# A change to a kernel

A Trainium2 kernel in Tile. Each change is traced through the code before it is run; then its result is given, and at the end why.

## The inputs

From the reference program:

~~~python
D_MODEL = 1024
BATCH = 1
SEQ = 1024
DEPTH = 2
CHUNK = 64
Q_BLOCK = 128
RMS_EPS = 1e-6
LN_EPS = 1e-5
ROPE_THETA = 500000.0
ROPE_FRACTION = 4
DIFF_HEADS = D_MODEL // 256
DIFF_HEAD_DIM = 64
DIFF_WIDTH = DIFF_HEADS * 2 * DIFF_HEAD_DIM
CONV_CHANNELS = D_MODEL - DIFF_WIDTH
CONV_WIDTH = 31
SSM_CHANNELS = D_MODEL // 4
SSM_GROUP = 16
SSM_GROUPS = SSM_CHANNELS // SSM_GROUP
SSM_STATE = 64
DT_MIN = 1e-3
DT_MAX = 1e-1
MLA_V_DIM = 128
MLA_HEADS = (D_MODEL - SSM_CHANNELS) // MLA_V_DIM
MLA_NOPE_DIM = 128
MLA_ROPE_DIM = 64
MLA_Q_RANK = D_MODEL // 4
MLA_KV_RANK = D_MODEL // 8
MLA_ROPE_THETA = 10000.0
D_FF = -(-8 * D_MODEL // (3 * 256)) * 256
EVEN_IN = 3 * DIFF_WIDTH + 2 * CONV_CHANNELS
ODD_IN = SSM_CHANNELS + MLA_Q_RANK + MLA_KV_RANK + MLA_ROPE_DIM
kernel_name = 'chunk_causal_hybrid_diffattn_conformer_s5_mla'
~~~

The reference program's inputs, by name, type and shape:

~~~text
x: float32 [1, 1024, 1024]
l0_mix_pre: float32 [1024]
l0_mix_post: float32 [1024]
l0_w_in: float32 [1024, 2560]
l0_lambda_q1: float32 [64]
l0_lambda_k1: float32 [64]
l0_lambda_q2: float32 [64]
l0_lambda_k2: float32 [64]
l0_subln: float32 [128]
l0_dw_w: float32 [31, 512]
l0_dw_b: float32 [512]
l0_conv_ln_g: float32 [512]
l0_conv_ln_b: float32 [512]
l0_w_out: float32 [1024, 1024]
l0_ffn_pre: float32 [1024]
l0_ffn_post: float32 [1024]
l0_w_gate: float32 [1024, 2816]
l0_w_up: float32 [1024, 2816]
l0_w_down: float32 [2816, 1024]
l1_mix_pre: float32 [1024]
l1_mix_post: float32 [1024]
l1_w_in: float32 [1024, 704]
l1_a_re: float32 [16, 64]
l1_a_im: float32 [16, 64]
l1_log_dt: float32 [16]
l1_b_re: float32 [16, 64, 16]
l1_b_im: float32 [16, 64, 16]
l1_c_re: float32 [16, 16, 64]
l1_c_im: float32 [16, 16, 64]
l1_d_skip: float32 [16, 16]
l1_w_glu: float32 [256, 256]
l1_b_glu: float32 [256]
l1_q_norm: float32 [256]
l1_w_uq: float32 [256, 1152]
l1_kv_norm: float32 [128]
l1_w_ukv: float32 [128, 1536]
l1_w_out: float32 [1024, 1024]
l1_ffn_pre: float32 [1024]
l1_ffn_post: float32 [1024]
l1_w_gate: float32 [1024, 2816]
l1_w_up: float32 [1024, 2816]
l1_w_down: float32 [2816, 1024]
~~~

## The kernel

This version passes the check below. Parts that the changes do not touch are left out, as marked.

~~~python
import math
from contextlib import ExitStack
import numpy as np
import concourse.bass as bass
import concourse.tile as tile
from concourse import mybir
from concourse.masks import make_identity
from concourse._compat import with_exitstack
F32 = mybir.dt.float32
F32R = mybir.dt.float32r
BF16 = mybir.dt.bfloat16
AF = mybir.ActivationFunctionType
# ... lines 13 to 16 left out
DRAM = bass.MemoryType.DRAM
P = 128
S = 1024
D = 1024
HALF = 512
NF = 22
ND = 8
RMS_EPS = 1e-6
LN_EPS = 1e-5
CW = 31
# ... lines 27 to 63 stand in the diff
        c = self.const
        self.ident = c.tile([P, P], F32, name="ident")
        make_identity(nc, self.ident)
        self.ones = c.tile([P, P], F32, name="ones")
        nc.gpsimd.memset(self.ones, 1.0)
        self.mhalf = c.tile([P, 1], F32, name="mhalf")
        nc.gpsimd.memset(self.mhalf, -0.5)
        self.tmp = ctx.enter_context(tc.tile_pool(name="tmp", bufs=4))
        self.small = ctx.enter_context(tc.tile_pool(name="small", bufs=4))
        self.h1 = io["o_h1"] if "o_h1" in io else self.dr.tile([S, D], F32, name="h1")
        self.h2 = io["o_h2"] if "o_h2" in io else self.dr.tile([S, D], F32, name="h2")
        self.h3 = io["o_h3"] if "o_h3" in io else self.dr.tile([S, D], F32, name="h3")
        self.part = self.dr.tile([S, D], F32, name="part")
    def ob(self, name):
        self.flip = not getattr(self, "flip", False)
        return self.pp.tile([P, HALF], F32, tag="o" if self.flip else "f", name=name, bufs=1)
    def col(self, ap, n, name):
# ... lines 81 to 93 stand in the diff
        nc = self.nc
        r = self.small.tile([P, 1], F32, tag="rstd", name="rstd")
        nc.gpsimd.tensor_scalar(r, ss, 1.0 / n, eps, op0=ALU.mult, op1=ALU.add)
        nc.gpsimd.tensor_tensor(r, r, self.mhalf, op=ALU.pow)
        return r
    def sumsq(self, a):
        ss = self.small.tile([P, 1], F32, tag="ss", name="ss")
        junk = self.tmp.tile([P, D], BF16, tag="t", name="junk")
        if len(a.shape) == 3:
# ... lines 103 to 116 left out
    def x_tiles(self, xp, n=2):
        return [xp.tile([P, 4, 2, HALF], F32R, tag="x", name="xt") for _ in range(n)]
    def xs(self, X, d, lo=0, hi=HALF):
        t = X[d // 4]
        return t[:, d % 4, 0, lo:hi], t[:, d % 4, 1, lo:hi]
    def proj_cm(self, ps, W, X):
        wh, wl = W
        for d in range(ND):
            c = slice(d * P, (d + 1) * P)
            self.mm3(ps, (wh[:, c], wl[:, c]), self.xs(X, d), d == 0, d == ND - 1)
# ... lines 127 to 129 left out
    def first_norm(self, x, X, pool):
        nc = self.nc
        rows = []
        for tb in range(8):
            r = pool.tile([P, D], F32, tag="nt", name="nt", bufs=5)
            nc.sync.dma_start(r, x[tb * P:(tb + 1) * P, :])
            rows.append(r)
# ... lines 137 to 140 left out
        for tb, r in enumerate(rows):
# ... lines 142 to 146 left out
    def sandwich(self, acc, tb, res, hout, gpost, gpre, r, eng):
        nc = self.nc
        v3 = lambda t: t.rearrange("p (k c) -> p k c", k=2) if len(t.shape) == 2 else t
# ... lines 150 to 156 left out
        if gpre is not None:
            rs = self.sumsq(r)
            nc.vector.scalar_tensor_tensor(acc, r, rs, v3(gpre), op0=ALU.mult, op1=ALU.mult)
    def to_T(self, xn, X, b):
        nc = self.nc
        for q in range(2):
# ... lines 163 to 166 left out
            hi = X[q][:, :, 0, b * P:(b + 1) * P]
            nc.scalar.copy(hi, tr)
            nc.vector.tensor_tensor(X[q][:, :, 1, b * P:(b + 1) * P], tr, hi.bitcast(F32), op=ALU.subtract)
    def conv(self, X, first, pool):
# ... lines 171 to 173 left out
        Y = self.yp.tile([P, 4, S], F32, tag="y", name="yconv")
        for cc in range(4):
            wa, wg = first if cc == 0 else [self.unit(io["w_in0"][2 * cc + k]) for k in range(2)]
            cu = pool.tile([P, CW - 1 + S], F32, tag="cu", name="cu", bufs=2)
# ... lines 178 to 202 left out
    def conv_norm(self, Y, hf):
# ... lines 204 to 206 left out
        s1 = self.tmp.tile([P, HALF], F32, tag="t", name="s1")
# ... lines 208 to 212 left out
        s2 = self.tmp.tile([P, HALF], F32, tag="t", name="s2")
        for c in range(4):
# ... lines 215 to 218 left out
            else:
                sq = self.tmp.tile([P, HALF], F32, tag="t", name="sq")
                nc.scalar.activation(sq, y, AF.Square)
                nc.gpsimd.tensor_tensor(s2, s2, sq, op=ALU.add)
        yield
        r = self.rstd_a(s2, 512, LN_EPS)
        yield
# ... lines 226 to 231 left out
        yield
# ... lines 233 to 244 left out
    def rstd_b(self, r, tag="tr"):
# ... lines 246 to 249 left out
        rs = self.tmp.tile([P, HALF], F32, tag="t", name="rsb")
        nc.scalar.copy(rs, rb)
        return rs
    def rope_cm(self, ps, cos, sin, pool, eng):
        nc = self.nc
        raw = pool.tile([P, HALF], F32, tag="rr", name="rr", bufs=2)
        nc.scalar.copy(raw, ps)
        sw = pool.tile([P, HALF], F32, tag="rw", name="rw", bufs=1)
        nc.sync.dma_start(sw[0:64, :], raw[64:128, :])
        nc.sync.dma_start(sw[64:128, :], raw[0:64, :])
        eng.tensor_tensor(raw, raw, cos, op=ALU.mult)
        eng.tensor_tensor(sw, sw, sin, op=ALU.mult)
        eng.tensor_tensor(raw, raw, sw, op=ALU.add)
        return raw
    def qk0(self, X, Yc, pool):
        nc, io = self.nc, self.io
        cos = pool.tile([P, S], F32, tag="cos", name="cos", bufs=1)
        sin = pool.tile([P, S], F32, tag="sin", name="sin", bufs=1)
        nc.sync.dma_start(cos, io["rope0"][0])
        nc.sync.dma_start(sin, io["rope0"][1])
        self.qk_s = [self.dr.tile([HALF, 2, S], F32, name=f"{n}_s") for n in "qk"]
        self.v_s = self.dr.tile([S, 2, HALF], F32, name="v_s")
        for w, ch in ((0, 1), (0, 2), (1, 1), (1, 2), (0, 3), (1, 3), (0, 0), (1, 0)):
            W = self.unit(io["w_in0"][8 + 4 * w + ch])
# ... lines 274 to 284 left out
    def v0(self, X, Wv, sp):
        nc = self.nc
        for tb in range(8):
            ps = self.ob("psv")
            b = tb % 4
            for d in range(ND):
                wh, wl = Wv[d // 2]
                c = slice((d % 2) * HALF, (d % 2) * HALF + HALF)
                self.mm3(ps, self.xs(X[tb // 4], d, b * P, (b + 1) * P), (wh[:, c], wl[:, c]), d == 0, d == ND - 1)
            hi = sp.tile([P, HALF], F32R, tag="vh", name="vh", bufs=2)
            nc.scalar.copy(hi, ps)
            nc.sync.dma_start(self.v_s[tb * P:(tb + 1) * P, 0, :], hi.bitcast(F32))
            lo = sp.tile([P, HALF], F32R, tag="vl", name="vl", bufs=1)
            nc.vector.tensor_tensor(lo, ps, hi.bitcast(F32), op=ALU.subtract)
            nc.sync.dma_start(self.v_s[tb * P:(tb + 1) * P, 1, :], lo.bitcast(F32))
# ... lines 300 to 319 left out
    def banks(self, n):
        r = []
        for b in range(0, n, HALF):
            w = min(HALF, n - b)
            r.append((b, max(w, 256)))
        return r
    def pv(self, hf, Wt, offs, V, pool):
# ... lines 327 to 329 left out
        for i in range(ni):
            j0 = max(0, i - 4 * hf)
            lo = min(j0 * P, 256)
# ... lines 333 to 337 left out
            if j0 * P > lo:
                nc.gpsimd.memset(pt[:, :, lo:j0 * P].bitcast(F32), 0.0)
            nc.scalar.copy(pt[:, 0, v], tr[:, v])
            nc.vector.tensor_tensor(pt[:, 1, v], tr[:, v], pt[:, 0, v].bitcast(F32), op=ALU.subtract)
            self.mm3(o[:, lo:HALF], (V[0][:, i, :], V[1][:, i, :]), (pt[:, 0, lo:HALF], pt[:, 1, lo:HALF]), i == 0, i == ni - 1)
        return o
    def slots(self, n):
        ring = iter(range(10 ** 6))
        def take(name):
            k = next(ring) % n
            p = next(p for top, p in self.rings if k < top)
            return p.tile([P, S], F32R, tag=f"b{k}", name=name, bufs=1)
        return take
    def head0_qk(self, h, take):
# ... lines 352 to 354 left out
        for c in range(2 * h, 2 * h + 2):
            m, hi, lo = take("bm"), take("bh"), take("bl")
            for t, src in ((m, (k[c][0], k[c][1])), (hi, (q[c][0],) * 2), (lo, (q[c][1],) * 2)):
                nc.sync.dma_start(t[0:64, :].bitcast(F32), src[0])
                nc.sync.dma_start(t[64:128, :].bitcast(F32), src[1])
            M.append(m)
            Q.append((hi, lo))
        return Q, M
    def head0_v(self, h, take):
        V = []
        for k in range(2):
            t = take("bv").rearrange("p (b e) -> p b e", b=8)
            self.nc.sync.dma_start(t.bitcast(F32), self.v_s[:, k, h * P:(h + 1) * P].rearrange("(b p) e -> p b e", p=P))
            V.append(t)
        return V
    def attn0(self, first, v0, take, wpool, mid, units, fill):
# ... lines 371 to 373 left out
        for h in range(4):
            for hf in range(2):
                st = self.sm0(h, hf, *cur[:2], wpool)
                if h == 0 and hf == 1:
                    v0()
                    pool = mid()
                    Y = self.yp.tile([P, 4, S], F32, tag="y", name="yattn")
# ... lines 381 to 386 left out
                if prev is not None:
                    o = self.pv0(prev, pool)
                if last is not None:
                    self.post0(*last, Y)
                if o is not None:
                    post = self.post0a(prev, o)
                prev = (*st, cur)
# ... lines 394 to 400 left out
    def sm0(self, h, hf, Q, M, pool):
# ... lines 402 to 406 left out
        for jj in range(4):
# ... lines 408 to 411 left out
            p1 = pool.tile([P, S], F32, tag="p1", name="p1", bufs=2)
            for c in range(2):
                ps = self.pp.tile([P, S], F32, tag="big", name="pss")
# ... lines 415 to 422 left out
            offs.append(off)
            off += n
        return h, hf, Wt, offs, sums
    def pv0(self, st, pool):
        h, hf, Wt, offs, sums, V = st
# ... lines 428 to 431 left out
    def post0a(self, st, o):
        nc = self.nc
        sums = st[4]
        sq = self.tmp.tile([P, HALF], F32, tag="t", name="osq")
# ... lines 436 to 438 left out
        return st, o, self.rstd_a(sq, P, s0)
    def post0(self, st, o, r, Y):
        h, hf = st[0], st[1]
        rs = self.rstd_b(r)
        self.nc.vector.scalar_tensor_tensor(Y[:, h, hf * HALF:(hf + 1) * HALF], o, self.sub8, rs, op0=ALU.mult, op1=ALU.mult)
    def w_out(self, Y, units, tb, pool, psum, jb=2):
# ... lines 445 to 450 left out
        for c in range(2):
            cs = slice(c * HALF, (c + 1) * HALF)
            ps = psum("psw")
            for k in range(n):
                wh, wl = units[k]
                self.mm3(ps, (jt[:, k, 0, :], jt[:, k, 1, :]), (wh[:, cs], wl[:, cs]), k == 0, k == n - 1)
            yield cs, ps
# ... lines 458 to 464 left out
    def w_out_last(self, Y, src, res, hout, gpost, gpre, G, pool, fin=None):
# ... lines 466 to 468 left out
        for tb in range(8):
# ... lines 470 to 474 left out
            done.append(a)
            if tb == 0 and fin is not None:
                fin()
            if tb >= 2:
                G.to_T(done[tb - 2], tb - 2)
            if tb == 6:
                G.pre(0, 0)
        G.pre(0, 1)
        G.to_T(done[6], 6)
        G.pre(1, 0)
        G.to_T(done[7], 7)
        G.pre(1, 1)
# ... lines 487 to 515 left out
    def reduce_angle(self, r, x, k):
        v = self.nc.vector
        v.tensor_scalar(k, x, 1.0 / (2 * math.pi), MAGIC, op0=ALU.mult, op1=ALU.add)
# ... lines 519 to 530 left out
    def s5_prep(self, pool):
# ... lines 532 to 537 left out
        sm = lambda n, sh=(P, 8): pool.tile(list(sh), F32, tag="p_" + n, name=n, bufs=1)
        big = lambda n: pool.tile([P, 2, 9 * 16], F32, tag="pbig", name=n, bufs=3)
        lam = sm("lam", (P, 3, 8))
        nc.sync.dma_start(lam, io["s5_lam"])
        bm = sm("bm", (P, 2, 8, 16))
        nc.sync.dma_start(bm, io["s5_b"])
        dsk = sm("dsk", (32, 8))
        nc.sync.dma_start(dsk, io["s5_d"])
        eye = sm("eye", (32, 16))
        nc.sync.dma_start(eye, io["s5_eye"])
# ... lines 548 to 575 stand in the diff
        v.tensor_copy(o3(ai), pi[:, :, 1:2])
        v.tensor_tensor(den, lr, lr, op=ALU.mult)
# ... lines 578 to 595 stand in the diff
        px = lambda t, g, n: t[:, g, 0:n].rearrange("p g (s o) -> p g s o", o=1).to_broadcast([P, 2, n, 16])
        hx = lambda t, g, n: t[:, g].rearrange("p g (o h) -> p g o h", o=1).to_broadcast([P, 2, n, 16])
        bz = sm("bz", (P, 2, 8, 32))
        v.memset(bz, 0.0)
# ... lines 600 to 626 stand in the diff
                for q in range(2):
                    for ri, xx in enumerate((xr, xi)):
                        nc.tensor.matmul(kp[:, q, :], bz[:, ri, 4 * ch + 2 * h + q, :], xx[:, q, 0:P], start=ri == 0, stop=ri == 1)
                nc.scalar.copy(K[:, q2], kp)
            g = slice(4 * ch, 4 * ch + 4)
            de = sm("de", (32, 4, 16))
            v.tensor_tensor(de, dsk[:, g].rearrange("p (g o) -> p g o", o=1).to_broadcast([32, 4, 16]), eye.rearrange("p (o h) -> p o h", o=1).to_broadcast([32, 4, 16]), op=ALU.mult)
            v.tensor_tensor(K[:, :, 0:16], K[:, :, 0:16], de, op=ALU.add)
            for s in range(8):
                for par in range(2):
                    sg = 7 - s
# ... lines 638 to 643 stand in the diff
            for h in range(2):
                q2 = slice(2 * h, 2 * h + 2)
                g = slice(4 * ch + 2 * h, 4 * ch + 2 * h + 2)
                w = lambda n: pool.tile([P, 2, P], F32, tag="pbig", name=n, bufs=3)
# ... lines 648 to 658 stand in the diff
        self.z_s = [self.dr.tile([P, 8, P], F32, name=f"z{c}_s") for c in range(2)]
        for ch in (1, 0):
            tl = lambda n, sh, b=1: pool.tile(list(sh), F32, tag=n, name=n, bufs=b)
            UT = tl("UT", (P, 8, P))
            nc.sync.dma_start(UT, self.u_s[ch].rearrange("s (h g) c -> (s h) g c", g=8))
            E = tl("E", (P, 4, 2, P))
            nc.sync.dma_start(E, self.E_s[ch])
            ph = tl("ph", (P, 3, 4, P))
            nc.sync.dma_start(ph, self.ph_s[ch])
            T = tl("T", (P, 4, 2, P))
# ... lines 669 to 707 left out
                    for ri in range(2):
                        nc.tensor.matmul(Y[:, q, par, :], C[:, ri, q, :], Xm[ri][:, q, par, :], start=False, stop=ri == 1)
            z = tl("C", (P, 8, P))
            nc.scalar.activation(z, Y.rearrange("p q r c -> p (q r) c"), AF.Gelu_apprx_tanh)
            nc.sync.dma_start(self.z_s[ch], z)
    def s5_glu(self, Y):
        nc, io = self.nc, self.io
        W = self.unit(io["w_glu"])
        bg = self.col(io["b_glu"], 2, "bglu")
        zt = []
# ... lines 718 to 726 stand in the diff
            for hf in range(2):
                cs = slice(hf * HALF, (hf + 1) * HALF)
                ps = self.pp.tile([P, HALF], F32, tag="f", name="psgl", bufs=1)
                for i in range(2):
                    c = slice((2 * j + i) * P, (2 * j + i + 1) * P)
                    hl = zt[i][1]
                    self.mm3(ps, (W[0][:, c], W[1][:, c]), (hl[0][:, cs], hl[1][:, cs]), i == 0, i == 1)
                out = Y[:, j, :].rearrange("p (c t) -> p t c", t=8)[:, 4 * hf:4 * hf + 4, :]
                nc.vector.tensor_scalar(out, ps.rearrange("p (t c) -> p t c", c=P), bg[:, j:j + 1], None, op0=ALU.add)
        nc.scalar.activation(Y[:, 0:2, :], Y[:, 0:2, :], AF.Sigmoid)
# ... lines 737 to 739 left out
    def mla_in(self, X, pool, sp, accB, x2a):
        nc, io = self.nc, self.io
        tab = self.yp.tile([P, 4, S], F32, tag="y", name="ropetab")
# ... lines 743 to 746 left out
        self.q1_s = self.dr.tile([768, S], F32, name="q1_s")
        self.k1_s = self.dr.tile([768, S], F32, name="k1_s")
        self.r1_s = self.dr.tile([512, S], F32, name="r1_s")
        self.v1_s = self.dr.tile([S, 768], F32, name="v1_s")
# ... lines 751 to 768 left out
        def c_mm(hf, chs):
            raws, sq = [], None
            for ch in chs:
# ... lines 772 to 775 left out
                q = self.tmp.tile([P, HALF], F32, tag="t", name="csq")
                nc.scalar.activation(q, ps, AF.Square)
                if sq is not None:
                    nc.gpsimd.tensor_tensor(q, q, sq, op=ALU.add)
                raws.append(r)
                sq = q
            return raws, sq
        def c_norm(hf, chs, raws, r4):
            rs = self.rstd_b(r4)
            for ch, r in zip(chs, raws):
# ... lines 786 to 792 left out
        for hf in range(2):
# ... lines 794 to 814 left out
            if hf == 0:
                x2a.close()
    def mla_proj(self, pool, sp, take):
        nc, io = self.nc, self.io
        U = [self.unit(io["w_mla"][k]) for k in range(4)]
        def cm(ps, unit, off, chs, hf):
            for n, ch in enumerate(chs):
# ... lines 822 to 840 left out
        def direct(unit, off, chs):
            h, l = take("bh"), take("bl")
            for hf in range(2):
                ps, _ = wide("psp")
# ... lines 845 to 864 left out
        for h in range(6):
# ... lines 866 to 870 left out
            if h == 0:
                pass
# ... lines 873 to 882 left out
    def attn1(self, Y0, mr, first, take, pool, units, fill):
        nc = self.nc
        Y1 = self.yp.tile([P, 4, S], F32, tag="y", name="yattn1")
        rs = [self.r1_s[i * P:(i + 1) * P, :].rearrange("(d c) t -> c d t", c=2) for i in range(4)]
        def raw(srcs, eng):
            r = self.wp.tile([P, S], F32, tag="raw", name="rawb")
            for part, src in srcs:
                nc.sync.dma_start(part(r), src)
            hi, l = take("bh"), take("bl")
            nc.scalar.copy(hi, r)
            eng.tensor_tensor(l, r, hi.bitcast(F32), op=ALU.subtract)
            return hi, l
        dup = lambda src: [(lambda r: r[0:64, :], src), (lambda r: r[64:128, :], src)]
        full = lambda src: [(lambda r: r, src)]
        r = self.wp.tile([P, S], F32, tag="raw", name="rawk")
# ... lines 898 to 901 left out
        def head(h):
# ... lines 903 to 907 left out
            else:
                kh, kl = raw(full(self.k1_s[hs, :]), eng)
                qh, ql = raw(full(self.q1_s[hs, :]), eng)
            rh, rl = raw(dup(rs[h // 2][h % 2]), eng)
            if h > 0:
                V = raw([(blocks, self.v1_s[:, hs].rearrange("(b p) e -> p b e", p=P))], eng)
# ... lines 914 to 917 left out
        for h in range(6):
            cur = nxt
            for hf in range(2):
                st = self.sm1(h, hf, *cur, pool)
# ... lines 922 to 927 left out
                if prev is not None:
                    self.pv1(prev, Y0, Y1, pool)
                prev = st
# ... lines 931 to 933 left out
    def sm1(self, h, hf, ops, V, pool):
# ... lines 935 to 940 left out
        for jj in range(4):
# ... lines 942 to 946 left out
            ps = self.pp.tile([P, S], F32, tag="big", name="pss")
# ... lines 948 to 955 left out
            offs.append(off)
            off += n
        return h, hf, Wt, offs, V
    def pv1(self, st, Y0, Y1, pool):
        h, hf, Wt, offs, V = st
# ... lines 961 to 963 left out
class Ffn:
    def __init__(self, K, p, left, right):
        self.K, self.nc, self.left, self.right = K, K.nc, left, right
        self.gu, self.dn = K.io[p + "gu"], K.io[p + "dn"]
        self.h_s = K.dr.tile([7, NF // 2, P, HALF], F32, name=p + "h_s")
        self.xs = ExitStack()
        bx = self.xs.enter_context(left(p + "bx"))
        self.ev = self.xs.enter_context(left(p + "ev"))
        b = lambda n: bx.tile([P, 4, 2, HALF], F32R, tag="b", name=n, bufs=3)
        self.B = {(0, 0): b("B11"), (1, 0): b("B21"), (1, 1): b("B22")}
        self.bx = bx
# ... lines 975 to 980 stand in the diff
        bs = slice(b * P, (b + 1) * P)
        for q in range(2):
            tr = K.pp.tile([P, 4, P], F32, tag="tr", name="tr")
            for k in range(4):
                d = q * 4 + k
                nc.tensor.transpose(tr[:, k, :], xn[:, d * P:(d + 1) * P], K.ident)
            nc.scalar.copy((self.F1 if t else self.F0)[:, q, :, bs], tr)
            if (q, t) in self.B:
                B = self.B[q, t]
                hi = B[:, :, 0, bs]
                nc.scalar.copy(hi, tr)
                nc.vector.tensor_tensor(B[:, :, 1, bs], tr, hi.bitcast(F32), op=ALU.subtract)
        if t:
            f = lambda F, q: F[:, q, :, bs]
            for o, x, y in zip(((0, 0), (1, 0), (1, 1), (0, 1)), ((1, 0), (1, 1), (1, 1), (0, 1)), ((0, 0), (1, 0), (0, 0), (1, 1))):
# ... lines 996 to 998 left out
        nc, K = self.nc, self.K
# ... lines 1000 to 1005 left out
        self.T1 = split(K.yp.tile([P, 4, 2, HALF], F32R, tag="y", name="T1"), F0[:, 0], nc.vector)
        self.T2 = split(t("T2"), F1[:, 1], nc.vector)
        self.T3 = split(t("T3"), F1[:, 0], nc.gpsimd)
        self.T4 = split(self.bx.tile([P, 4, 2, HALF], F32R, tag="f", name="T4"), F0[:, 1], nc.gpsimd)
        self.E = F0.rearrange("p q (k d) c -> p (q k) d c", d=2)
    def raw(self, src, n=2):
        r = self.K.wp.tile([P, 2, HALF], F32, tag="raw", name="raw")
        if src is not None:
            self.nc.sync.dma_start(r[:, 0:n], src)
# ... lines 1015 to 1023 stand in the diff
        for c in range(2):
            for d in range(4):
                ds = slice(d * P, (d + 1) * P)
                self.K.mm3(ps[c], (W[0][:, c, ds], W[1][:, c, ds]), (B[:, d, 0, :], B[:, d, 1, :]), d == 0, d == 3)
    def big(self, n):
        t = self.K.pp.tile([P, 2, HALF], F32, tag="big", name=n)
        return t, [t[:, 0], t[:, 1]]
    def duo(self, tag, n):
        if tag == "o":
            return [self.K.ob(n) for _ in range(2)]
# ... lines 1034 to 1039 stand in the diff
            nc.sync.dma_start(self.h_s[blk, i], g)
    def pre(self, i, step):
        nc, K = self.nc, self.K
        A = self.raw(self.gu[i, step])
        W = self.wsplit(A)
        if step == 0:
            t, ps = self.big("b1")
            self.prod(ps, W, self.B[0, 0])
            self.p1[i] = self.ev.tile([P, 2, HALF], F32, tag="p1", name="p1", bufs=2)
            nc.scalar.copy(self.p1[i], t)
        else:
            ps = self.duo("o", "b2")
            self.prod(ps, W, self.B[1, 0])
            c = [K.tmp.tile([P, HALF], F32, tag="t", name="c11") for _ in range(2)]
            for k in range(2):
                nc.vector.tensor_tensor(c[k], self.p1[i][:, k], ps[k], op=ALU.add)
            self.emit(c[0], c[1], 0, i)
            self.c11[i] = c
        return A
    def pair(self, i):
        v = self.nc.vector
        full = i not in self.p1
        E = self.E
        add = lambda o, a, b: v.tensor_tensor(o, a, b, op=ALU.add)
# ... lines 1064 to 1069 stand in the diff
        p1 = self.p1.pop(i)
        A21, A22 = self.raw(self.gu[i, 2]), self.raw(self.gu[i, 3])
        S = self.raw(None)
        add(S, A21, A22)
        b5 = self.duo("tr", "b5")
        self.prod(b5, self.wsplit(S), self.T1)
        sub(S, S, A11)
        t, ps = self.big("b6")
        self.prod(ps, self.wsplit(S), self.T2)
# ... lines 1079 to 1082 left out
        sub(A12, A12, S)
        b3 = self.duo("o", "b3")
        self.prod(b3, self.wsplit(A12), self.B[1, 1])
# ... lines 1086 to 1092 left out
        self.prod(ps, self.wsplit(A21), self.T3)
# ... lines 1094 to 1096 left out
        store(c12[:, 1], c12[:, 0], u4[:, 0], ALU.add, 1)
        store(u4[:, 1], c12[:, 1], c11[0], ALU.subtract, 5)
        b4 = self.duo("tr", "b4")
        self.prod(b4, self.wsplit(A22), self.T4)
        for k in range(2):
            add(p1[:, k], p1[:, k], b4[k])
        both(p1, 2)
        store(p1[:, 1], p1[:, 0], u4[:, 1], ALU.subtract, 4)
    def up(self, mid=None):
        with self.right("tc") as tc:
# ... lines 1107 to 1114 stand in the diff
        add = lambda o, a, b: v.tensor_tensor(o, a, b, op=ALU.add)
        hs = ExitStack()
        hp = hs.enter_context(self.left("hp"))
        acc15 = ap.tile([P, 4, 2, HALF], F32, tag="a15", name="acc15")
        acc6 = ap.tile([P, 4, HALF], F32, tag="a6", name="acc6")
        acc23 = K.yp.tile([P, 4, 2, HALF], F32, tag="y", name="acc23")
        acc47 = K.yp.tile([P, 4, 2, HALF], F32, tag="y", name="acc47")
        a = {1: acc15[:, :, 0], 5: acc15[:, :, 1], 6: acc6, 2: acc23[:, :, 0], 3: acc23[:, :, 1], 4: acc47[:, :, 0], 7: acc47[:, :, 1]}
        half = lambda tag: hp.tile([P, 2, HALF], F32R, tag=tag, name=tag, bufs=3)
        spare = [half("hh"), half("hl")]
# ... lines 1125 to 1128 left out
        def hsplit(r, n):
            hi, lo = (spare.pop(0), spare.pop(0)) if spare else (half("hh"), half("hl"))
            nc.scalar.copy(hi[:, 0:n], r[:, 0:n])
            v.tensor_tensor(lo[:, 0:n], r[:, 0:n], hi[:, 0:n].bitcast(F32), op=ALU.subtract)
            return hi, lo
        def mm(ps, HW, tb, n):
            ts = slice(tb * P, (tb + 1) * P)
            for i, (H, W) in enumerate(HW):
                for g in range(n):
                    K.mm3(ps, (H[0][:, g, ts], H[1][:, g, ts]), (W[0][:, g], W[1][:, g]), i + g == 0, (i, g) == (len(HW) - 1, n - 1))
        def prod(k, H, W, n, first):
            for tp in range(2):
                ps = K.pp.tile([P, 2, HALF], F32, tag="big", name=f"psd{k}")
                for b in range(2):
                    mm(ps[:, b], [(H, W)], 2 * tp + b, n)
                dst = a[k][:, 2 * tp:2 * tp + 2]
                if first and tp == 0:
                    nc.scalar.copy(dst, ps)
                elif first:
                    v.tensor_copy(dst, ps)
                else:
                    add(dst, dst, ps)
        def tools(i, n):
# ... lines 1152 to 1154 left out
            wx = lambda x: self.wsplit(x, n)
            ld = lambda blk: self.raw(self.dn[blk, i:i + n].rearrange("g p c -> p g c"), n)
            return g, hx, wx, ld
# ... lines 1158 to 1161 left out
        def top(i, n, last):
            g, hx, wx, ld = tools(i, n)
            first = i == 0
            B11 = ld(0)
            prod(1, hx(0), wx(B11), n, first)
            if last:
                comb(nc.gpsimd, 2, 2, 1)
            B12, T = ld(1), self.raw(None)
            g(T, B12, B11)
            prod(5, hx(1), wx(T), n, first)
# ... lines 1172 to 1175 left out
            prod(6, hx(5), wx(T), n, first)
# ... lines 1177 to 1180 left out
            prod(2, hx(2), wx(B21), n, first)
            prod(3, hx(4), wx(B22), n, first)
            return B12, B21, B22, T
        def low(i, n, B):
            g, hx, wx, ld = tools(i, n)
            B12, B21, B22, T = B
            g(B12, B22, B12)
            prod(7, hx(6), wx(B12), n, i == 0)
            g(B21, B21, T)
            prod(4, hx(3), wx(B21), n, i == 0)
# ... lines 1191 to 1195 left out
        if mid is not None:
            mid()
        B = top(i2, n, True)
        free = [t[:, 2 * j:2 * j + 2] for t in (a[1], a[5], a[6], a[1]) for j in range(2)]
        end(0, acc23, free[0:2], 0)
        g, hx2, wx, ld = tools(i2, n)
        _, hx1, _, ld1 = tools(i1, n)
        B12, B21, B22, T = B
        g(B12, B22, B12)
        HW7 = [(hx2(6), wx(B12))]
# ... lines 1206 to 1212 left out
        HW7.append((hx1(6), wx(C12)))
# ... lines 1214 to 1220 left out
        HW4 = [(hx2(3), wx(B21))]
# ... lines 1222 to 1224 left out
        HW4.append((hx1(3), wx(C21)))
        for tb in range(4):
            ps = K.pp.tile([P, HALF], F32, tag="big", name="ps4")
            mm(ps, HW4, tb, n)
            add(a[4][:, tb], a[4][:, tb], ps)
        hs.close()
        end(1, acc47, free[4:8], 0)
@with_exitstack
def trunk_kernel(ctx, tc, io, upto="all"):
    K = Trunk(ctx, tc, io)
    nc = tc.nc
# ... lines 1236 to 1241 stand in the diff
    with right("t1") as t1:
        first = K.first_norm(io["x"], X, t1)
        K.lam(t1)
    t2s = xst.enter_context(left("t2s"))
    with right("t2") as t2:
        Yc = K.conv(X, first, t2)
        K.qk0(X, Yc, t2)
    norms = [K.conv_norm(Yc, hf) for hf in range(2)]
    for _ in range(3):
        for n in norms:
            next(n)
    Wv = [K.unit(io["w_in0"][16 + u]) for u in range(4)]
    K.rings = [(6, ring.enter_context(right("ringa")))]
    take = K.slots(14)
    qk = K.head0_qk(0, take)
    t3a = ring.enter_context(right("t3a"))
    late, units = [], []
    def mid():
        xst.close()
        K.rings.append((14, ring.enter_context(right("ringb"))))
        late.append(ring.enter_context(right("t3b")))
        return ring.enter_context(right("t3", 2))
    Ya = K.attn0(qk, lambda: K.v0(X, Wv, t2s), take, t3a, mid, lambda: units.extend(K.unit(s) for s in wo[4:8]), lambda: [K.w_out_first(Yc, units, i, late[0]) for i in range(8)])
    ring.close()
    G = Ffn(K, "l0_", left, right)
    with right("t4") as t4:
        gpost = K.bcast(t4, io["l0_mix_post"], "gpost")
        gpre = K.bcast(t4, io["l0_ffn_pre"], "gpre")
        K.w_out_last(Ya, wo[0:4], io["x"], K.h1, gpost, gpre, G, t4)
# ... lines 1271 to 1277 stand in the diff
    def end0(hf, acc, res, b0):
        row = lambda b: acc[:, b].rearrange("p k c -> p (k c)")
        if hf == 0 and b0 == 0:
            st["g"] = K.bcast(f0, io["l0_ffn_post"], "gpost"), K.bcast(f0, io["l1_mix_pre"], "gpre")
        if hf == 1:
            xb = K.x_tiles(x2.enter_context(left("x2b", 2)))
            X1.extend((K.x_tiles(x2a.enter_context(left("x2a", 2))), xb))
            for b in range(4):
                K.to_T(st[0](b), X1[0], b)
        for b, r in enumerate(res, b0):
            K.sandwich(row(b), 4 * hf + b, K.h1, K.h2, *st["g"], r, nc.vector)
        st[hf] = row
    def prep():
        with left("pp5") as p5:
            K.s5_prep(p5)
    G.down(end0, f0)
    fn.close()
    if upto == "ffn0":
        x2a.close()
        x2.close()
        return K
    wo = [io["l1_w_out"][k * P:(k + 1) * P, :] for k in range(8)]
    with right("t5") as t5:
        with right("t5s") as t5s:
            K.mla_in(X1, t5, t5s, st[1], x2a)
            Y0 = K.yp.tile([P, 4, S], F32, tag="y", name="ymix1")
            x2.close()
            ring = ctx.enter_context(ExitStack())
            K.rings = [(6, ring.enter_context(left("ringc")))]
            take = K.slots(16)
            mr = K.rings[0][1].tile([P, S], F32R, name="mr")
            with right("s5") as s5:
                K.s5_main(s5)
                qkv = K.mla_proj(t5, t5s, take)
    t6 = ring.enter_context(left("t6", 2))
    K.rings.append((8, ring.enter_context(left("ringd"))))
    K.rings.append((16, ring.enter_context(right("ringe"))))
    t6b = ring.enter_context(right("t6b"))
    units = []
    Y1 = K.attn1(Y0, mr, qkv, take, t6, lambda: units.extend(K.unit(s) for s in wo[0:4]), lambda: [K.w_out_first(Y0, units, i, t6b) for i in range(8)])
    ring.close()
    G = Ffn(K, "l1_", left, right)
    with right("t7") as t7:
        gpost = K.bcast(t7, io["l1_mix_post"], "gpost")
        gpre = K.bcast(t7, io["l1_ffn_pre"], "gpre")
        K.w_out_last(Y1, wo[4:8], K.h2, K.h3, gpost, gpre, G, t7)
    if upto == "mix1":
        G.xs.close()
        return K
    G.up()
    with right("f1n") as f1:
        g1 = []
        def end1(hf, acc, res, b0):
            if not g1:
                g1.append(K.bcast(f1, io["l1_ffn_post"], "gpost"))
# ... lines 1333 to 1338 stand in the diff
    ang = np.arange(S, dtype=np.float32)[:, None] * inv[None, :]
    return np.cos(ang).T.astype(np.float32), np.sin(ang).T.astype(np.float32)
def _stat(w):
    n = w.shape[1] // P
    return np.ascontiguousarray(w.reshape(w.shape[0] // P, P, n, P).transpose(2, 1, 0, 3).reshape(n, P, w.shape[0]))
def _layout(inputs):
    a = {k: np.ascontiguousarray(v) for k, v in inputs.items()}
    io = {"x": a["x"].reshape(S, D)}
    w = a["l0_w_in"]
# ... lines 1348 to 1379 left out
    io["s5_eye"] = np.concatenate([np.eye(16, dtype=np.float32)] * 2)
# ... lines 1381 to 1393 left out
def kernel(**inputs):
# ... lines 1395 to 1398 left out
    for name, a in _layout(inputs).items():
        arrays[f"in_{name}_dram"] = a
        io[name] = nc.dram_tensor(f"in_{name}_dram", a.shape, mybir.dt.from_np(a.dtype), kind="ExternalInput").ap()
    io["o_out"] = nc.dram_tensor("out_0_dram", (1, S, D), F32, kind="ExternalOutput").ap().rearrange("o s d -> (o s) d")
# ... lines 1403 to 1406 left out
~~~

## The check

Each version is built for the chip and then run in the instruction-level simulator with its race detector on. The run must end, and the outputs must be finite and agree with the reference within bounds. A version can fail by a data race, a semaphore race, a deadlock, NaN or inf, wrong values, a read of memory that it has not written, or a refusal by the build. The simulator fills memory that was never written with NaN and refuses most reads of bytes that still belong to an earlier tile. Tile gives a tile its slot at its first write; tiles of one tag take their slots in the order in which the code first writes them, while other ready work may be reordered; a deadlock over slots is found when the kernel is built.

## Change 1, to the kernel above

~~~diff
--- before.py
+++ after.py
@@ -27,37 +27,13 @@
 NEG = -1.0e30
 MAGIC = 12582912.0
 TWO_PI = (6.28125, 1.9350051879882812e-3, 3.0199159819898705e-7)
-class Carve:
-    def __init__(self, pool, n):
-        self.bases = [pool.tile([P, 1024], F32, tag=t, name=f"carve{i}") for i, t in zip(range(n), ("wl", "wh", "raw", "wl"))]
-        self.used = [0] * n
-        self.tags = {}
-    def tile(self, shape, dtype, tag, name, bufs=1):
-        n = math.prod(shape[1:])
-        if tag not in self.tags:
-            cuts = []
-            for _ in range(bufs):
-                b = next(i for i, u in enumerate(self.used) if u + n <= 1024)
-                cuts.append((b, self.used[b]))
-                self.used[b] += n
-            self.tags[tag] = [cuts, 0, n]
-        rec = self.tags[tag]
-        assert n <= rec[2]
-        b, o = rec[0][rec[1] % len(rec[0])]
-        rec[1] += 1
-        t = self.bases[b][0:shape[0], o:o + n]
-        if dtype != F32:
-            t = t.bitcast(dtype)
-        if len(shape) > 2:
-            d = "abcd"[:len(shape) - 1]
-            t = t.rearrange(f"p ({' '.join(d)}) -> p {' '.join(d)}", **{k: v for k, v in zip(d[1:], shape[2:])})
-        return t
 class Trunk:
     def __init__(self, ctx, tc, io):
         self.ctx, self.tc, self.nc, self.io = ctx, tc, tc.nc, io
         nc = self.nc
         self.const = ctx.enter_context(tc.tile_pool(name="const", bufs=1))
         self.wp = ctx.enter_context(tc.tile_pool(name="wp", bufs=5))
+        self.wx, self.turns = None, {"wh": 0, "wl": 0}
         self.yp = ctx.enter_context(tc.tile_pool(name="yp", bufs=2))
         self.pp = ctx.enter_context(tc.tile_pool(name="pp", bufs=2, space=PSUM))
         self.dr = ctx.enter_context(tc.tile_pool(name="dr", bufs=1, space=DRAM))
@@ -81,13 +57,25 @@
         t = self.const.tile([P, n], F32, name=name)
         self.nc.sync.dma_start(t, ap)
         return t
+    def more(self, right):
+        self.wx = ExitStack()
+        self.wxp = self.wx.enter_context(right("wx", 2))
+    def less(self):
+        self.wx.close()
+        self.wx = None
+    def wsp(self, tag, shape, name):
+        n = self.turns[tag] % 5
+        self.turns[tag] += 1
+        if self.wx is not None and n >= 3:
+            return self.wxp.tile(shape, F32R, tag=tag, name=name)
+        return self.wp.tile(shape, F32R, tag=tag, name=name, bufs=3)
     def unit(self, src):
         nc = self.nc
         raw = self.wp.tile([P, 1024], F32, tag="raw", name="raw")
         nc.sync.dma_start(raw, src)
-        hi = self.wp.tile([P, 1024], F32R, tag="wh", name="wh")
+        hi = self.wsp("wh", [P, 1024], "wh")
         nc.scalar.copy(hi, raw)
-        lo = self.wp.tile([P, 1024], F32R, tag="wl", name="wl")
+        lo = self.wsp("wl", [P, 1024], "wl")
         nc.gpsimd.tensor_tensor(lo, raw, hi.bitcast(F32), op=ALU.subtract)
         return hi, lo
     def rstd(self, ss, n, eps):
@@ -548,28 +536,34 @@
         lr, li = lam[:, 0, :], lam[:, 1, :]
         dt = sm("dt")
         v.tensor_copy(dt, self.exp_acc(lam[:, 2, :], pool, "xd"))
+        yield
         x = sm("x")
         v.tensor_tensor(x, lr, dt, op=ALU.mult)
         mag = sm("mag")
         v.tensor_copy(mag, self.exp_acc(x, pool, "xm"))
+        yield
         rho = sm("rho")
         v.tensor_scalar(x, x, 8.0, None, op0=ALU.mult)
         v.tensor_copy(rho, self.exp_acc(x, pool, "xr"))
+        yield
         th, k = sm("th"), sm("k")
         v.tensor_tensor(x, li, dt, op=ALU.mult)
         self.reduce_angle(th, x, k)
+        yield
         cs, sn = sm("cs"), sm("sn")
         self.sincos(cs, sn, th)
         pr, pi = sm("pr", (P, 8, 9)), sm("pi", (P, 8, 9))
         tp = sm("tp", (P, 8, 4))
         v.memset(pr[:, :, 0:1], 1.0)
         v.memset(pi[:, :, 0:1], 0.0)
+        yield
         o3 = lambda t: t.rearrange("p (g o) -> p g o", o=1)
         v.tensor_tensor(pr[:, :, 1:2], o3(mag), o3(cs), op=ALU.mult)
         v.tensor_tensor(pi[:, :, 1:2], o3(mag), o3(sn), op=ALU.mult)
         for w in (1, 2, 4):
             sl, bc = slice(1, 1 + w), lambda t: t[:, :, w:w + 1].to_broadcast([P, 8, w])
             self.cmul(pr[:, :, 1 + w:1 + 2 * w], pi[:, :, 1 + w:1 + 2 * w], pr[:, :, sl], pi[:, :, sl], bc(pr), bc(pi), tp[:, :, 0:w])
+            yield
         nr, den, fr, fi = sm("nr"), sm("den"), sm("fr"), sm("fi")
         ai = sm("ai")
         v.tensor_scalar(o3(nr), pr[:, :, 1:2], -1.0, None, op0=ALU.add)
@@ -578,18 +572,21 @@
         v.tensor_tensor(k, li, li, op=ALU.mult)
         v.tensor_tensor(den, den, k, op=ALU.add)
         v.reciprocal(den, den)
+        yield
         v.tensor_tensor(fr, nr, lr, op=ALU.mult)
         v.tensor_tensor(k, ai, li, op=ALU.mult)
         v.tensor_tensor(fr, fr, k, op=ALU.add)
         v.tensor_tensor(fr, fr, den, op=ALU.mult)
         v.tensor_tensor(fi, ai, lr, op=ALU.mult)
         v.tensor_tensor(k, nr, li, op=ALU.mult)
+        yield
         v.tensor_tensor(fi, fi, k, op=ALU.subtract)
         v.tensor_tensor(fi, fi, den, op=ALU.mult)
         bb = sm("bb", (P, 2, 8, 16))
         tb = sm("tb", (P, 8, 16))
         b16 = lambda t: o3(t).to_broadcast([P, 8, 16])
         self.cmul(bb[:, 0], bb[:, 1], b16(fr), b16(fi), bm[:, 0], bm[:, 1], tb)
+        yield
         cm = sm("bm", (P, 2, 8, 16))
         nc.sync.dma_start(cm, io["s5_c"])
         vw = lambda t, n: t[:, :, 0:n * 16].rearrange("p g (s h) -> p g s h", h=16)
@@ -600,27 +597,29 @@
         for par in range(2):
             r = slice(par * 64, par * 64 + 64)
             v.tensor_copy(bz[r, :, :, par * 16:par * 16 + 16], bb[r])
-        z = self.tmp.tile([P, 4, P], F32, tag="t", name="pz")
+        z = pool.tile([P, 4, P], F32, tag="pst", name="pz")
         nc.gpsimd.memset(z, 0.0)
         for ch in range(2):
             for par in range(2):
                 nc.sync.dma_start(self.T_s[ch][:, :, par, :], z)
         for ch in range(2):
-            K = pool.tile([32, 4, P], F32, tag="pK", name="K", bufs=2)
+            K = pool.tile([32, 4, P], F32, tag="pK", name="K")
             for h in range(2):
                 q2 = slice(2 * h, 2 * h + 2)
                 g = slice(4 * ch + 2 * h, 4 * ch + 2 * h + 2)
                 er, ei, et = big("er"), big("ei"), big("et")
                 self.cmul(vw(er, 8), vw(ei, 8), px(pr, g, 8), px(pi, g, 8), hx(bb[:, 0], g, 8), hx(bb[:, 1], g, 8), vw(et, 8))
+                yield
                 tr = self.pp.tile([P, 2, 2, P], F32, tag="tr", name="trE")
                 for ri, e in enumerate((er, ei)):
                     for q in range(2):
                         nc.tensor.transpose(tr[:, q, ri, :], e[:, q, 0:P], self.ident)
-                st = self.tmp.tile([P, 2, 2, P], F32, tag="t", name="pst")
+                st = pool.tile([P, 2, 2, P], F32, tag="pst", name="pst")
                 nc.scalar.copy(st, tr)
                 nc.sync.dma_start(self.E_s[ch][:, q2], st)
                 xr, xi, xt = big("xr"), big("xi"), big("xt")
                 self.cmul(vw(xr, 9), vw(xi, 9), px(pr, g, 9), px(pi, g, 9), hx(cm[:, 0], g, 9), hx(cm[:, 1], g, 9), vw(xt, 9), neg_im=True)
+                yield
                 for ri, xx in enumerate((xr, xi)):
                     nc.sync.dma_start(self.C_s[ch][:, ri, q2], xx[:, :, 16:16 + P])
                 kp = self.pp.tile([32, 2, P], F32, tag="tr", name="kp")
@@ -638,6 +637,7 @@
                     nc.sync.dma_start(self.T_s[ch][sg * 16:sg * 16 + 16, :, par, s * 16:P], K[par * 16:par * 16 + 16, :, 0:P - s * 16])
         v.tensor_scalar(x, th, 8.0, None, op0=ALU.mult)
         self.reduce_angle(th, x, k)
+        yield
         it = sm("tb", (P, P))
         nc.gpsimd.iota(it, pattern=[[1, P]], base=0, channel_multiplier=0, allow_small_or_imprecise_dtypes=True)
         for ch in range(2):
@@ -648,11 +648,13 @@
                 an, kk, co = w("an"), w("kk"), w("co")
                 v.tensor_tensor(an, o3(th)[:, g].to_broadcast([P, 2, P]), it.rearrange("p (o c) -> p o c", o=1).to_broadcast([P, 2, P]), op=ALU.mult)
                 self.reduce_angle(an, an, kk)
+                yield
                 self.sincos(co, kk, an)
                 nc.sync.dma_start(self.ph_s[ch][:, 0, q2], co)
                 nc.sync.dma_start(self.ph_s[ch][:, 1, q2], kk)
                 v.tensor_copy(an, o3(rho)[:, g].to_broadcast([P, 2, P]))
                 v.memset(an[:, :, 0:1], 0.0)
+                yield
                 nc.sync.dma_start(self.ph_s[ch][:, 2, q2], an)
     def s5_main(self, pool):
         nc, v = self.nc, self.nc.vector
@@ -718,9 +720,9 @@
         for ch in range(2):
             z = self.wp.tile([P, S], F32, tag="raw", name="zt")
             nc.sync.dma_start(z.rearrange("p (t c) -> p t c", t=8), self.z_s[ch].rearrange("(t h) g c -> (h g) t c", h=16))
-            hi = self.wp.tile([P, S], F32R, tag="wh", name="zh")
+            hi = self.wsp("wh", [P, S], "zh")
             nc.scalar.copy(hi, z)
-            lo = self.wp.tile([P, S], F32R, tag="wl", name="zl")
+            lo = self.wsp("wl", [P, S], "zl")
             nc.vector.tensor_tensor(lo, z, hi.bitcast(F32), op=ALU.subtract)
             zt.append((z, (hi, lo)))
         for j in range(2):
@@ -975,6 +977,7 @@
         self.F1 = bx.tile([P, 2, 4, HALF], F32, tag="f", name="F1")
         self.F0 = K.yp.tile([P, 2, 4, HALF], F32, tag="y", name="F0")
         self.p1, self.c11 = {}, {}
+        self.side = iter(())
     def to_T(self, xn, tb):
         K, nc = self.K, self.nc
         t, b = tb // 4, tb % 4
@@ -1015,9 +1018,9 @@
         return r
     def wsplit(self, r, n=2):
         K, nc = self.K, self.nc
-        hi = K.wp.tile([P, 2, HALF], F32R, tag="wh", name="wh")
+        hi = K.wsp("wh", [P, 2, HALF], "wh")
         nc.scalar.copy(hi[:, 0:n], r[:, 0:n])
-        lo = K.wp.tile([P, 2, HALF], F32R, tag="wl", name="wl")
+        lo = K.wsp("wl", [P, 2, HALF], "wl")
         nc.gpsimd.tensor_tensor(lo[:, 0:n], r[:, 0:n], hi[:, 0:n].bitcast(F32), op=ALU.subtract)
         return hi, lo
     def prod(self, ps, W, B):
@@ -1034,6 +1037,7 @@
         return [self.K.pp.tile([P, HALF], F32, tag=tag, name=n) for _ in range(2)]
     def emit(self, g, u, blk, i):
         nc = self.nc
+        next(self.side, None)
         nc.scalar.activation(g, g, AF.Silu)
         nc.vector.tensor_tensor(g, g, u, op=ALU.mult)
         if blk is not None:
@@ -1064,6 +1068,7 @@
         sub = lambda o, a, b: v.tensor_tensor(o, a, b, op=ALU.subtract)
         both = lambda c, blk: self.emit(c[:, 0], c[:, 1], blk, i)
         def store(o, x, y, op, blk):
+            next(self.side, None)
             self.nc.gpsimd.tensor_tensor(o, x, y, op=op)
             self.nc.sync.dma_start(self.h_s[blk, i], o)
         A11, A12 = [self.pre(i, k) if full else self.raw(self.gu[i, k]) for k in range(2)]
@@ -1107,8 +1112,10 @@
             self.x_sums(tc)
             for i in range(NF // 2):
                 if i == 2 and mid is not None:
-                    mid()
+                    self.side = mid()
                 self.pair(i)
+            for _ in self.side:
+                pass
         self.xs.close()
     def down(self, end, ap, mid=None):
         nc, K, v = self.nc, self.K, self.nc.vector
@@ -1236,6 +1243,7 @@
     right = lambda name, bufs=1: tc.tile_pool(name=name, bufs=bufs, side="right", reuse_waits="tile")
     left = lambda name, bufs=1: tc.tile_pool(name=name, bufs=bufs, side="left", reuse_waits="tile")
     wo = [io["l0_w_out"][k * P:(k + 1) * P, :] for k in range(8)]
+    K.more(right)
     ring, xst = ctx.enter_context(ExitStack()), ctx.enter_context(ExitStack())
     xp = xst.enter_context(left("x1", 3))
     X = [[*K.x_tiles(xp, 1), K.yp.tile([P, 4, 2, HALF], F32R, tag="y", name="xt")], K.x_tiles(xp)]
@@ -1271,7 +1279,10 @@
     if upto == "mix0":
         G.xs.close()
         return K
-    G.up(lambda: K.s5_prep(Carve(K.wp, 4)))
+    K.less()
+    with right("pp5") as p5:
+        G.up(lambda: K.s5_prep(p5))
+    K.more(right)
     x2, x2a, fn = ExitStack(), ExitStack(), ExitStack()
     X1, st = [], {}
     f0 = fn.enter_context(right("f0n"))
@@ -1333,6 +1344,7 @@
             for b, r in enumerate(res, b0):
                 K.sandwich(acc[:, b].rearrange("p k c -> p (k c)"), 4 * hf + b, K.h3, io["o_out"], g1[0], None, r, nc.vector if hf else nc.gpsimd)
         G.down(end1, f1)
+    K.less()
     return K
 def _rope(n, theta):
     inv = (np.float32(theta) ** (-np.arange(0, n, 2, dtype=np.float32) / np.float32(n))).astype(np.float32)
~~~

### Trace

1. The hunks, in order.
- `Carve` goes.
- `Trunk.__init__` gains `self.wx`, `self.turns`.
- `more`, `less`, `wsp` are new: tags `wh`/`wl` get 3 buffers in `wp` and 2 in a right-hand pool `wx`. `unit` uses `wsp`.
- `s5_prep` becomes a generator. `pz` and `pst` move from `tmp` tag `t` to its pool under tag `pst`; `K` drops from 2 buffers to 1.
- `s5_glu` and `wsplit` use `wsp`.
- `Ffn` gets `self.side`; `emit` and `store` step it; `up` sets it at `i == 2` and drains it after the loop.
- `trunk_kernel` opens `wx` first, closes it before `G.up`, opens `pp5` on the right around it, reopens `wx`, and closes it at the end.

2. Ring of `wh`/`wl`. Turns 0, 1, 2 go to `wp` slots 0, 1, 2; turns 3, 4 to `wx` slots 0, 1; turn 5 has `n = 0` and takes `wp` slot 0, which was turn 0's. Turn 8 has `n = 3` and takes turn 3's slot. Does any window of five turns hold two tiles of one slot? Turns 4 to 8 are wx1, wp0, wp1, wp2, wx0: all distinct. While `wx` is open each tag has five buffers in all, as many as the old five-buffer tag. Four held units (`Wv`, or `wo[4:8]`) fit.

3. Counter across the phases. With `self.wx` None, every turn goes to `wp` and the count still runs, so reopening may start at `n = 4`. Then 4, 0, 1, 2, 3 gives wx0, three `wp` slots, wx1. Distinct again, whatever the start.

4. Three buffers during `up`. Each call there has the form `self.prod(b5, self.wsplit(S), self.T1)`: one hi and one lo, consumed by the product written next. `pre` does the same. No printed line of `pair` keeps a split past its `prod`, so three is enough and no slot cycle forms. Lines 1079 to 1082 and 1086 to 1092 are left out.

5. Tiles of `wx` alive at `K.less()`. The units of `w_out_last` and the splits of `G.pre(0, 0)` to `G.pre(1, 1)` are read by products written before the close. What survives is `p1` in `ev`, `c11` in `tmp`, and raw loads in `wp`. No reader of `wx` follows the close.

6. Stack order on the right. At the first `less`, `ring.close()` has closed ringa, t3a, ringb, t3b and t3, and `with right("t4")` has ended; `Ffn` opened `bx` and `ev` on the left. So `wx` is on top. Then `pp5`, with `tc` nested inside `up`. After that `wx` precedes `f0n`, t5, t5s, s5, ringe, t6b, t7, the second `tc` and `f1n`, all of which end before the last `K.less()`.

7. Space. `wp` was 5 × 3 × 4096 = 61440 B. It is now 20480 + 2 × 3 × 4096 = 45056 B, and `wx` is 2 × 2 × 4096 = 16384 B: 61440 again while open. During `up`, `pp5` stands in the freed 16384 B. Its printed tiles: lam 96, bm 1024, dsk 32, eye 64, dt/x/mag/rho/th/k 192, cs/sn 64, pr/pi 576, tp 128, nr/den/fr/fi/ai 160, bb 1024, tb 512, bz 2048, de 256, pK 2048, pbig 3 × 1152 = 3456, pst 2048: 13728 B, each a multiple of 32 B. That leaves 2656 B for what `exp_acc` allocates, whose body is left out. The old `Carve` held the same helpers plus a second pK of 2048 B, without pst of 2048 B, in 16384 B. The two totals agree, so the peak does not grow.

8. Real tiles in place of cuts. A cut could be read after its tag came round; a pool tile could not. `cm = sm("bm", ...)` comes after `cmul` made `bb`, and old `bm` is not read again. `it = sm("tb", (P, P))` is 128 floats, as is [8, 16], and `tb` was last read in that `cmul`. `er, ei, et` give way to `xr, xi, xt` after the transposes; `an, kk, co` use 256 of 288 floats. `pz` is read by four DMAs before `pst` needs the slot. `K` for ch 1 waits for ch 0's `T_s` DMAs, written earlier. All waits point backwards.

9. Unwritten bytes. `e[:, q, 0:P]` reads 128 columns and `vw(er, 8)` writes 8 × 16 = 128. `xx[:, :, 16:16 + P]` ends at 144 and `vw(xr, 9)` writes 144. `K` is filled by `K[:, q2]` for h = 0 and 1; `bz` has a memset. Nothing is read ahead of its writer.

10. Generator. Calling `s5_prep(p5)` runs nothing; its first `next` is in `emit` of `pre(2, 1)`. Statement order inside is kept, and `for _ in self.side` finishes it inside `up`, with `p5` still open. The nested `prep`, which would discard the generator, has no caller: `G.down(end0, f0)` passes no `mid`. The second `G.up()` keeps `iter(())`. `s5_main` therefore comes after every write of `E_s`, `C_s`, `T_s`, `ph_s`.

11. PSUM tag `tr`, two slots, now shared mid-pair: could `trE` need a slot that `b5` or `b4` holds while their release depends on `trE`? `b4`'s readers `add(p1[:, k], p1[:, k], b4[k])` precede `both(p1, 2)` in the code. `b5`'s readers are left out. Were a step to fall before them, they would still need only products and vector work, none of which reads a prep tile, so they remain ready. No cycle is shown.

12. Accumulation in the bank. `next` is never called inside `prod`, so no prep matmul divides a group in the code. `kp` holds two groups in one bank, q = 0 finished before q = 1 starts; the Trainium skill states that first_mm clears written bits over the whole bank × quadrants and not data, so q = 0's finished sums stay. The slot is not shared with an open group.

13. Tag `t`, four slots. `c` takes two per pair, held in `c11`, the first until the store of block 5 and the second until that of block 6. Moving `pz` and `pst` out means that printed prep code takes none. `sincos` (body within lines 519 to 530) is left out and takes no pool; two slots would be free in any case from i = 2 on. Whether it uses them is not shown.

14. Weighing. Slots, stack order, space and first writes all close on printed lines. The riskiest new access is `trE`/`kp` in tag `tr` between the pair's products; it closes on prep results feeding nothing in `pair`. What is left is unseen code: a `wh`/`wl` user elsewhere, or helper scratch. The forecast is that the version passes.

Verdict before the run: it passes the check (chance of passing: 80 in 100).

### Result

The version passed the check.

## Why change 1 passed

A near version deadlocked:

~~~text
DeadlockException: Deadlock detected!
Tile raw_5972 (needed by I-5973, InstTensorTensor from kernel.py::1079) is waiting for a slot of tag 'raw' (without tag= or offset=, a tile's tag is its name) of pool 'wp' (bufs=5); all of that tag's slots are held by carve2_5171, raw_5882, raw_5915, raw_5968, raw_5970.
If the tiles on a line above must be live at the same time, raise bufs= for their tag or give some of them another tag.
  line 1422, in kernel: with tile.TileContext(nc, schedule_with_timeline_sim=True) as tc:
~~~

From that version to this one (the hunks that bear on the fault; 7 others are left out):

~~~diff
--- before.py
+++ after.py
@@ -28,29 +28,4 @@
 MAGIC = 12582912.0
 TWO_PI = (6.28125, 1.9350051879882812e-3, 3.0199159819898705e-7)
-class Carve:
-    def __init__(self, pool, n):
-        self.bases = [pool.tile([P, 1024], F32, tag=t, name=f"carve{i}") for i, t in zip(range(n), ("wl", "wh", "raw", "wl"))]
-        self.used = [0] * n
-        self.tags = {}
-    def tile(self, shape, dtype, tag, name, bufs=1):
-        n = math.prod(shape[1:])
-        if tag not in self.tags:
-            cuts = []
-            for _ in range(bufs):
-                b = next(i for i, u in enumerate(self.used) if u + n <= 1024)
-                cuts.append((b, self.used[b]))
-                self.used[b] += n
-            self.tags[tag] = [cuts, 0, n]
-        rec = self.tags[tag]
-        assert n <= rec[2]
-        b, o = rec[0][rec[1] % len(rec[0])]
-        rec[1] += 1
-        t = self.bases[b][0:shape[0], o:o + n]
-        if dtype != F32:
-            t = t.bitcast(dtype)
-        if len(shape) > 2:
-            d = "abcd"[:len(shape) - 1]
-            t = t.rearrange(f"p ({' '.join(d)}) -> p {' '.join(d)}", **{k: v for k, v in zip(d[1:], shape[2:])})
-        return t
 class Trunk:
     def __init__(self, ctx, tc, io):
@@ -82,11 +58,23 @@
         self.nc.sync.dma_start(t, ap)
         return t
+    def more(self, right):
+        self.wx = ExitStack()
+        self.wxp = self.wx.enter_context(right("wx", 2))
+    def less(self):
+        self.wx.close()
+        self.wx = None
+    def wsp(self, tag, shape, name):
+        n = self.turns[tag] % 5
+        self.turns[tag] += 1
+        if self.wx is not None and n >= 3:
+            return self.wxp.tile(shape, F32R, tag=tag, name=name)
+        return self.wp.tile(shape, F32R, tag=tag, name=name, bufs=3)
     def unit(self, src):
         nc = self.nc
         raw = self.wp.tile([P, 1024], F32, tag="raw", name="raw")
         nc.sync.dma_start(raw, src)
-        hi = self.wp.tile([P, 1024], F32R, tag="wh", name="wh")
+        hi = self.wsp("wh", [P, 1024], "wh")
         nc.scalar.copy(hi, raw)
-        lo = self.wp.tile([P, 1024], F32R, tag="wl", name="wl")
+        lo = self.wsp("wl", [P, 1024], "wl")
         nc.gpsimd.tensor_tensor(lo, raw, hi.bitcast(F32), op=ALU.subtract)
         return hi, lo
@@ -1031,7 +1019,7 @@
     def wsplit(self, r, n=2):
         K, nc = self.K, self.nc
-        hi = K.wp.tile([P, 2, HALF], F32R, tag="wh", name="wh")
+        hi = K.wsp("wh", [P, 2, HALF], "wh")
         nc.scalar.copy(hi[:, 0:n], r[:, 0:n])
-        lo = K.wp.tile([P, 2, HALF], F32R, tag="wl", name="wl")
+        lo = K.wsp("wl", [P, 2, HALF], "wl")
         nc.gpsimd.tensor_tensor(lo[:, 0:n], r[:, 0:n], hi[:, 0:n].bitcast(F32), op=ALU.subtract)
         return hi, lo
@@ -1291,5 +1280,8 @@
         G.xs.close()
         return K
-    G.up(lambda: K.s5_prep(Carve(K.wp, 4)))
+    K.less()
+    with right("pp5") as p5:
+        G.up(lambda: K.s5_prep(p5))
+    K.more(right)
     x2, x2a, fn = ExitStack(), ExitStack(), ExitStack()
     X1, st = [], {}
~~~

The easiest place to break was tag `raw` of `wp`, five slots. By the read of `add(S, A21, A22)`, `pair` holds A11, A12, A21 and A22, because `sub(S, S, A11)` and `sub(A12, A12, S)` come later. With S that is five live tiles.

The near version already stepped the prep inside `pair`, but ran it on `Carve(K.wp, 4)`, whose third base takes tag `raw`. Its message shows `carve2_5171` on one slot, four raw tiles on the others, and `raw_5972` waiting. These are likely A11, A12, A21, A22 and S.

The base is freed only after its last user. Prep pieces not yet reached likely include `trE` and `kp`; their tag `tr` is first written in code order, so behind `b5`, which needs S. The message names the holders, not this return path.

In the kernel before the change the same carve stood, but `mid()` wrote the whole prep before `pair(2)`, so its release depended on nothing later.

Now `with right("pp5") as p5:` and `K.s5_prep(p5)` leave all five raw slots to `pair`. The split of `wh`/`wl` pays for it: `wsp` keeps three buffers each in `wp`, and the other two each, 16384 B, sit in `wx`, closed during `up`. The slot rule comes from Tile and the message.

On a chip. No chip run of this version is shown, and a pass in the simulator leaves that open.

The trace in hindsight. The forecast was right. Step 7 came nearest: it saw prep get its own 16384 B, but as space only. No step counted five raw tiles in `pair`, so the real risk was not closed. Step 11 asked whether `pair` waits on prep, but only through `tr`.

Step 14 is false: "Slots, stack order, space and first writes all close on printed lines." Raw slots were not counted, and steps 4, 7, 11 and 13 lean on left-out lines. Step 5 wrongly lists raw loads among what survives `K.less()`: the raw tile in `pre` is last read by `wsplit`, and for i = 0 and 1 `pair` loads A11 and A12 again; its conclusion about `wx` is not affected.

The recounts hold: 61440, 45056, 13728 and 2656 B. The pass settles the doubts about `exp_acc` scratch, the readers of `b5`, and other users of `wh`/`wl`, for the build and simulator.

To carry over. When a helper that ran in one piece is spread through a loop, count every slot it holds across the loop body, tag by tag, against the body's own peak of live tiles, and follow whether its release waits on that body.
